# A change to a kernel

A Trainium2 kernel in Tile. Each change is traced through the code before it is run; then its result is given, and at the end why.

## The inputs

From the reference program:

~~~python
D_MODEL = 1024
BATCH = 1
SEQ = 1024
DEPTH = 1
D_MIX = D_MODEL
CONV_WIDTH = D_MIX // 2
ATTN_WIDTH = D_MIX - CONV_WIDTH
DIFF_HEAD_DIM = 64
N_DIFF_HEADS = ATTN_WIDTH // (2 * DIFF_HEAD_DIM)
ROT_DIM = DIFF_HEAD_DIM // 4
ROPE_THETA = 500000.0
CONV_KERNEL = 31
D_FF = 2816
Q_BLOCK = 128
N_SUBLAYERS = 3
N_MOD = 3 * N_SUBLAYERS
IN_COLS = 2 * CONV_WIDTH + 3 * ATTN_WIDTH
ALPHA = (2.0 * DEPTH) ** 0.25
BETA = (8.0 * DEPTH) ** -0.25
LN_EPS = 1e-5
kernel_name = "hybrid_conformer_diffattn_macaron_deepnorm_adaln"
_first_inputs = setup_inputs
_narrow_inputs = setup_inputs
~~~

The reference program's inputs, by name, type and shape:

~~~text
x: float32 [1, 1024, 1024]
c: float32 [1, 1024]
w_ada: float32 [1, 1024, 9216]
b_ada: float32 [1, 9216]
ffn1_w_in: float32 [1, 1024, 5632]
ffn1_w_out: float32 [1, 2816, 1024]
ln1_g: float32 [1, 1024]
ln1_b: float32 [1, 1024]
mix_w_in: float32 [1, 1024, 2560]
conv_w: float32 [1, 31, 512]
conv_b: float32 [1, 512]
conv_ln_g: float32 [1, 512]
conv_ln_b: float32 [1, 512]
lambda_q1: float32 [1, 64]
lambda_k1: float32 [1, 64]
lambda_q2: float32 [1, 64]
lambda_k2: float32 [1, 64]
subln_g: float32 [1, 128]
mix_w_out: float32 [1, 1024, 1024]
ln2_g: float32 [1, 1024]
ln2_b: float32 [1, 1024]
ffn2_w_in: float32 [1, 1024, 5632]
ffn2_w_out: float32 [1, 2816, 1024]
ln3_g: float32 [1, 1024]
ln3_b: float32 [1, 1024]
~~~

## The kernel

This version passes the check below. Parts that the changes do not touch are left out, as marked.

~~~python
import concourse.bass as bass
import concourse.tile as tile
from concourse import mybir
from concourse._compat import with_exitstack
from concourse.masks import make_identity
F32 = mybir.dt.float32
F32R = mybir.dt.float32r
I32 = mybir.dt.int32
AF = mybir.ActivationFunctionType
ALU = mybir.AluOpType
AX = mybir.AxisListType
PSUM = bass.MemoryType.PSUM
P = 128
T = 1024
NT = T // P
D = 1024
KD = D // P
FF = 2816
NJ = FF // P
NK = NJ // 2
H = 512
ALPHA = 2.0 ** 0.25
EPS = 1e-5
LAM_INIT = 0.2
HEAP = 30
STAGGER = 7
XB = 8
WO = 4
TM = 2
XA, XD = 18, 1
XS = [((2, 1, 3, 6, 5, 7, 4)[i // NK], i % NK) for i in [XA + XD * t for t in range(4)] + [4 * NK + 2 + 2 * t for t in range(4)]]
KPOST = (2, 5)
QS = "001"
MSEQ = "m5 G0 f0 r0V f1 d5 r1G !m6 f2 r2V f3 d6 r3G m7 d7 F0 !X0GV x0V | !Y0VG p01 p02 s0GV y0V F2 G1 t0V F1 s1VV t1G s2VV p11 !F3 !X1GV s3VV b0 t2V t3V u0GV b1 v0V u1GG v1V b2 b3 !p12 Y1GG u3VV u2GV v2V v3V x1V !p06 y1G p05 !p16 !p07 p15 !p03 !p17 p04 W0 p13 !p14"
OY = 3
ST = 5
CL = 30
CF = 3
AHEAD = 4
LATE = 0
SEQ = "a0 M03 w0 x0 G0 a1 H0d x1 R0VGVGV M12 x2 a2 H1 M24 S0 g0 a3 R1VGVGG H2 g1 x3 R2VGVGG M33 H3d R3VVVGV g2 g3"
@with_exitstack
def layer_kernel(ctx, tc, a, out):
    nc = tc.nc
    V, S, G, PE, SY = nc.vector, nc.scalar, nc.gpsimd, nc.tensor, nc.sync
    const = ctx.enter_context(tc.tile_pool(name="const", bufs=1))
    small = ctx.enter_context(tc.tile_pool(name="small", bufs=6))
    heap = ctx.enter_context(tc.tile_pool(name="heap", bufs=1))
    psum = ctx.enter_context(tc.tile_pool(name="psum", bufs=1, space=PSUM))
    dram = ctx.enter_context(tc.tile_pool(name="dram", bufs=1, space=bass.MemoryType.DRAM))
    def pool(name):
        return tc.tile_pool(name=name, bufs=1, reuse_waits="tile")
    def slot(name, shape=(P, 2, H), dt=F32R):
        return heap.tile(list(shape), dt, tag="h", bufs=HEAP, name=name)
    def bank(name, dt=F32):
        return psum.tile([P, H], dt, tag="ps", bufs=4, name=name)
    def wide(name, dt=F32):
        return psum.tile([P, T], dt, tag="sc", bufs=2, name=name)
    def quad(name, odd):
        if odd:
            return [bank(f"{name}{i}") for i in range(4)]
        two = [wide(f"{name}{i}") for i in range(2)]
        return [w[:, h * H : (h + 1) * H] for w in two for h in range(2)]
    c_raw = const.tile([P, KD], F32, name="c_raw")
    SY.dma_start(c_raw, a["c"].rearrange("o (p j) -> (o p) j", j=KD))
    bada_raw = heap.tile([72, T], F32, tag="h", bufs=HEAP, name="bada_raw")[:, 0:P]
    S.dma_start(bada_raw, a["b_ada"].rearrange("o (r p) -> (o r) p", p=P))
    ident = const.tile([P, P], F32, name="ident")
    make_identity(nc, ident)
    ones = const.tile([P, P], F32, name="ones")
    V.memset(ones, 1.0)
    mhalf = const.tile([P, 4], F32, name="mhalf")
    G.memset(mhalf, -0.5)
    c_act = const.tile([P, KD], F32, name="c_act")
    S.activation(c_act, c_raw, AF.Silu)
    bada = const.tile([P, 72], F32, name="bada")
# ... lines 77 to 79 left out
    ident_r = const.tile([P, P], F32R, name="ident_r")
    vec = const.tile([P, 45], F32, name="vec")
    sub_g = const.tile([P, 1], F32, name="sub_g")
    convw = const.tile([P, 4, 32], F32, name="convw")
    ropec = const.tile([P, NT, 2, 16], F32, name="ropec")
    neg_lam = const.tile([P, 1], F32, name="neg_lam")
    lsum = const.tile([P, 2], F32, name="lsum")
    lexp = const.tile([P, 2], F32, name="lexp")
    def late_consts(wp, tag, bufs):
        vec_raw = wp.tile([45, P], F32, tag=tag, bufs=bufs, name="vec_raw")
        for n, nm in enumerate(("ln1_g", "ln1_b", "ln2_g", "ln2_b")):
            SY.dma_start(vec_raw[8 * n : 8 * n + 8, :], a[nm].rearrange("o (r p) -> (o r) p", p=P))
        for n, nm in enumerate(("conv_b", "conv_ln_g", "conv_ln_b")):
            SY.dma_start(vec_raw[32 + 4 * n : 36 + 4 * n, :], a[nm].rearrange("o (r p) -> (o r) p", p=P))
        SY.dma_start(vec_raw[44:45, :], a["subln_g"])
        cw_raw = wp.tile([31, H], F32, tag=tag, bufs=bufs, name="cw_raw")
        SY.dma_start(cw_raw, a["conv_w"][0])
        cps = bank("consts_ps")
        PE.transpose(cps[:, 0:45], vec_raw, ident[:45, :45])
        V.tensor_copy(vec, cps[:, 0:45])
        cps = bank("convw_ps")
        for i in range(4):
            PE.transpose(cps[:, i * 32 : i * 32 + 31], cw_raw[:, i * P : (i + 1) * P], ident[:31, :31])
        V.tensor_copy(convw[:, :, 0:31], cps[:, 0:P].rearrange("p (i j) -> p i j", i=4)[:, :, 0:31])
        V.tensor_copy(ident_r, ident)
        V.tensor_scalar(sub_g, vec[:, 44:45], 1.0 - LAM_INIT, None, ALU.mult)
        SY.dma_start(ropec, a["rope"].rearrange("(t p) e i -> p t e i", p=P))
        lraw = wp.tile([P, 4, 64], F32, tag=tag, bufs=bufs, name="lraw")
        for n, nm in enumerate(("lambda_q1", "lambda_k1", "lambda_q2", "lambda_k2")):
            SY.dma_start(lraw[:, n], a[nm].partition_broadcast(P))
        V.tensor_tensor(lraw[:, 0], lraw[:, 0], lraw[:, 1], ALU.mult)
        V.tensor_tensor(lraw[:, 2], lraw[:, 2], lraw[:, 3], ALU.mult)
        V.tensor_reduce(lsum[:, 0:1], lraw[:, 0], axis=AX.X, op=ALU.add)
        V.tensor_reduce(lsum[:, 1:2], lraw[:, 2], axis=AX.X, op=ALU.add)
    def bcol(s, m):
        return bada[:, (s * 3 + m) * KD : (s * 3 + m + 1) * KD]
    def lncol(n):
        return vec[:, 8 * n : 8 * n + 8]
    def split(hi, lo, x, eng=V):
        a = S.copy(hi, x)
        b = eng.tensor_tensor(lo, x, hi.bitcast(F32), ALU.subtract)
        return a.ins, b.ins
    w_ada = a["w_ada"][0].rearrange("(p j) n -> p j n", j=KD)
    def ada_acc(raws, acc):
        n = 0
        for raw in raws:
            for jj in range(raw.shape[1]):
                if n == 0:
                    V.tensor_scalar(acc, raw[:, jj], c_act[:, 0:1], None, ALU.mult)
                else:
                    V.scalar_tensor_tensor(acc, raw[:, jj], c_act[:, n : n + 1], acc, ALU.mult, ALU.add)
                n += 1
    def ada_chunk(wp, take, s, m, half):
        col = (s * 3 + m) * D + half * H
        acc = wp.tile([P, H], F32, tag="ada_acc", bufs=1, name=f"ada{s}{m}{half}")
        raws = []
        for q in range(4):
            raw = take(f"adaw{s}{m}{half}{q}")
            SY.dma_start(raw, w_ada[:, 2 * q : 2 * q + 2, col : col + H])
            raws.append(raw)
        ada_acc(raws, acc)
        return acc
    mods = {}
    def ada_cols(wp, take, s, m, half):
        if half == 0:
            mods[s, m] = const.tile([P, KD], F32, name=f"mod{s}{m}")
        acc = ada_chunk(wp, take, s, m, half)
        def rest():
            ps = bank(f"adac{s}{m}{half}")
            for i in range(4):
                PE.matmul(ps[:, i : i + 1], lhsT=acc[:, i * P : (i + 1) * P], rhs=ones[:, 0:1], start=True, stop=True)
            hs = slice(4 * half, 4 * half + 4)
            V.tensor_tensor(mods[s, m][:, hs], ps[:, 0:4], bcol(s, m)[:, hs], ALU.add)
        return rest
    def ada_gate(wp, take, s, w, g, half):
        if half == 0:
            SY.dma_start(g, a["b_ada"][:, (s * 3 + 2) * D : (s * 3 + 3) * D].partition_broadcast(P))
        acc = ada_chunk(wp, take, s, 2, half)
        def rest():
            ps = bank(f"adag{s}{half}")
            PE.matmul(ps, lhsT=ones, rhs=acc, start=True, stop=True)
            sl = g[:, half * H : (half + 1) * H]
            V.tensor_scalar(sl, sl, w, w, ALU.mult, ALU.add)
            V.scalar_tensor_tensor(sl, ps, w, sl, ALU.mult, ALU.add)
        return rest
    def raw_slot(name):
        return slot(name, dt=F32)
    def ln_affine(s):
        A = const.tile([P, KD], F32, name=f"A{s}")
        B = const.tile([P, KD], F32, name=f"B{s}")
        shift, scale = mods[s, 0], mods[s, 1]
        V.tensor_scalar(scale, scale, 1.0, None, ALU.add)
        V.tensor_tensor(A, scale, lncol(2 * (s - 1)), ALU.mult)
        V.tensor_tensor(B, scale, lncol(2 * (s - 1) + 1), ALU.mult)
        V.tensor_tensor(B, B, shift, ALU.add)
        return A, B
    def rstd_of(var, eps, name):
        v = small.tile([P, 1], F32, tag="rs_v", bufs=4, name=f"rv_{name}")
        V.tensor_scalar(v, var, eps, None, ALU.add)
        r = small.tile([P, 1], F32, tag="rs_r", bufs=4, name=f"rr_{name}")
        G.tensor_tensor(r, v, mhalf[:, 0:1], ALU.pow)
        return r
    def tile_stats(x, name):
        st = small.tile([P, 2, 6], F32, tag="ln_st", bufs=4, name=f"st_{name}")
        for i in range(2):
            V.bn_stats(st[:, i], x[:, i * H : (i + 1) * H])
        mv = small.tile([P, 2], F32, tag="ln_mv", bufs=4, name=f"mv_{name}")
        V.bn_aggr(mv, st.rearrange("p n s -> p (n s)"))
        return mv
    def norm_tile(x, name):
        mv = tile_stats(x, name)
        r = rstd_of(mv[:, 1:2], EPS, name)
        nm = small.tile([P, 1], F32, tag="ln_nm", bufs=4, name=f"nm_{name}")
        last = V.tensor_scalar(nm, mv[:, 0:1], -1.0, r, ALU.mult, ALU.mult)
        S.activation(x, x, AF.Identity, bias=nm, scale=r)
        return last.ins
    def row_bcast(nm, wp=None):
        t = wp.tile([P, D], F32, name=f"row_{nm}") if wp else slot(f"row_{nm}", (P, D), F32)
        SY.dma_start(t, a[nm].partition_broadcast(P))
        return t
    def affine(x, g, b, eng=G):
        eng.tensor_tensor(x, x, g, ALU.mult)
        eng.tensor_tensor(x, x, b, ALU.add)
    def transpose4(name, srcs):
        ps = bank(name)
        for i, x in enumerate(srcs):
            PE.transpose(ps[:, i * P : (i + 1) * P], x, ident)
        return ps
    def h_of(dst, ps, A, B, k):
        S.activation(dst, ps, AF.Identity, bias=B[:, k : k + 1], scale=A[:, k : k + 1])
    def right_first(name, ops, hb, eng=V):
        hi, lo = slot(f"{name}bh"), slot(f"{name}bl")
        split(hi, lo, hb, eng)
        ops["B11"].append((hi[:, 0], lo[:, 0]))
        ops["B21"].append((hi[:, 1], lo[:, 1]))
    def right_second(name, ops, hb, hc, eng=G, lo=V):
        t12 = slot(f"{name}t12", dt=F32)
        eng.tensor_tensor(t12[:, 0], hc[:, 0], hb[:, 0], ALU.subtract)
        eng.tensor_tensor(t12[:, 1], hc[:, 1], t12[:, 0], ALU.subtract)
        right_t(name, ops, 1, t12, lo)
        return t12
    def right_third(name, ops, hb, hc, t12, eng=G, lo=V):
        t34 = slot(f"{name}t34", dt=F32)
        eng.tensor_tensor(t34[:, 0], hc[:, 1], hc[:, 0], ALU.subtract)
        eng.tensor_tensor(t34[:, 1], hb[:, 1], t12[:, 1], ALU.subtract)
        if len(ops["B22"]) <= len(ops["T3"]):
            right_b22(name, ops, hc)
        return right_t(name, ops, 3, t34, lo)
    def right_b22(name, ops, hc):
        b22 = slot(f"{name}b22")
        split(b22[:, 0], b22[:, 1], hc[:, 1])
        ops["B22"].append((b22[:, 0], b22[:, 1]))
    def right_t(name, ops, n, t, lo_eng=V):
        hi, lo = slot(f"{name}t{n}h"), slot(f"{name}t{n}l")
        last = split(hi, lo, t, lo_eng)
        for e in range(2):
            ops[f"T{n + e}"].append((hi[:, e], lo[:, e]))
        return last
    def new_ops():
        return {n: [] for n in ("B11", "B21", "B22", "T1", "T2", "T3", "T4")}
    TAGS = {
        "ra": ([P, 3, 4, P], 2), "r4": ([P, 4, 4, P], 2), "mw": ([P, 2, H], 2), "rb": ([P, 4, P], 2), "ah": ([P, 3, 4, P], 2), "al": ([P, 3, 4, P], 2),
        "sf": ([P, 2, 4, P], 2), "sh": ([P, 2, 4, P], 3), "sl": ([P, 2, 4, P], 3), "gf": ([P, T], 2),
    }
    def in_tags(wp, order):
        for tag in order.split():
            shape, bufs = TAGS[tag]
            wp.tile(shape, F32, tag=tag, bufs=bufs, name=f"{tag}_")
    raw_pool = {}
    def in_load(wp, s, w_in, j):
        rp = raw_pool.get(s, wp)
        if s == 0:
            r4 = rp.tile([P, 4, 4, P], F32, tag="r4", bufs=2, name=f"r4{s}_{j}")
            ra, rb = r4[:, 0:3], r4[:, 3]
        else:
            ra = rp.tile([P, 3, 4, P], F32, tag="ra", bufs=2, name=f"ra{s}_{j}")
            rb = rp.tile([P, 4, P], F32, tag="rb", bufs=2, name=f"rb{s}_{j}")
            r4 = None
        ke = w_in.rearrange("(k e p) n -> p e k n", e=2, p=P)
        k1, k2 = ke[:, 0], ke[:, 1]
        g, u = slice(j * P, (j + 1) * P), slice(FF + j * P, FF + (j + 1) * P)
        for dst, src in ((ra[:, 0], k1[:, :, g]), (ra[:, 1], k2[:, :, g]), (rb, k1[:, :, u]), (ra[:, 2], k2[:, :, u])):
            SY.dma_start(dst, src)
        return ra, rb, r4
    def in_gate(wp, s, j, raws):
        ra, _, _ = raws
        ah = wp.tile([P, 3, 4, P], F32R, tag="ah", bufs=2, name=f"ah{s}_{j}")
        al = wp.tile([P, 3, 4, P], F32R, tag="al", bufs=2, name=f"al{s}_{j}")
        split(ah, al, ra)
        return {n: (ah[:, i], al[:, i]) for i, n in enumerate(("A11", "A12", "A22"))}
    def in_sums(wp, s, j, raws, left, eng=V, order=(0, 1)):
        ra, rb, r4 = raws
        if s == 2 and order == (0, 1) and j in (1, 2):
            eng = G
        if s == 0:
# ... lines 275 to 281 left out
        else:
            sf = [wp.tile([P, 2, 4, P], F32, tag="sf", bufs=2, name=f"sf{s}_{j}_{i}") for i in range(2)]
# ... lines 284 to 287 left out
        for i in order:
            sh = wp.tile([P, 2, 4, P], F32R, tag="sh", bufs=3, name=f"sh{s}_{j}_{i}")
            sl = wp.tile([P, 2, 4, P], F32R, tag="sl", bufs=3, name=f"sl{s}_{j}_{i}")
            split(sh, sl, r4[:, i::2] if s == 0 else sf[i])
            for e in range(2):
                n = 2 * i + (1 - e if s == 0 else e) + 1
                left[f"S{n}"] = (sh[:, e], sl[:, e])
    def in_weights(wp, s, w_in, j):
        raws = in_load(wp, s, w_in, j)
        left = in_gate(wp, s, j, raws)
        in_sums(wp, s, j, raws, left, V)
        return left
    def product(ps, left, right, ks=range(4), more=False):
        wh, wl = left
        for k in ks:
            xh, xl = right[k]
            for n, (w, x) in enumerate(((wh, xh), (wh, xl), (wl, xh))):
                pe_last[:] = [PE.matmul(
                    ps, lhsT=w[:, k], rhs=x, start=k == 0 and n == 0 and not more, stop=k == 3 and n == 2,
                    skip_group_check=more,
                ).ins]
# ... lines 309 to 313 left out
    def flush():
        while late:
            late.pop(0)()
    def in_steps(wp, s, j, L, ops, gd, begun={}):
        q = G if j >= NJ - 1 else SY
        k, odd = divmod(j, 2)
        cp = {}
        def store(n, x):
            late.append(lambda: q.dma_start(gd[n][k], x))
        def temp(n):
            cp[n] = wp.tile([P, H], F32, tag="cp", bufs=5, name=f"{n}_{s}_{j}")
            return cp[n]
        def prod(left, right, ps=None):
            if left in begun:
                return begun[left]
            more = ps is not None
            ps = ps if more else bank(f"fi{s}_{j}{left}")
            product(ps, L[left], ops[right], more=more)
            return ps
        c0 = c1 = None
        apart = "S2" in begun
        def p1():
            nonlocal c0, c1
            cp["a"] = prod("A11", "B11")
            S.copy(temp("p1"), cp["a"])
            flush()
            gf = wp.tile([P, T], F32, tag="gf", bufs=2, name=f"gf{s}_{j}")
            c0, c1 = gf[:, 0:H], gf[:, H:T]
        def p2():
            V.tensor_tensor(c0, prod("A12", "B21"), cp["p1"], ALU.add)
            S.activation(c0, c0, AF.Silu)
        def p6():
            cp["a"] = prod("S2", "T2", cp["a"])
            if apart:
                V.tensor_tensor(temp("u2"), cp["a"], cp["p1"], ALU.add)
            else:
                S.copy(temp("u2"), cp["a"])
        def p5():
            cp["b"] = prod("S1", "T1")
            S.copy(temp("p5"), cp["b"])
            if apart:
                V.tensor_tensor(cp["p5"], cp["p5"], cp["p1"], ALU.add)
        def p7():
            V.tensor_tensor(cp["p5"], prod("S3", "T3", cp["a"]), cp["p5"], ALU.add)
        def p3():
            V.tensor_tensor(c1, prod("S4", "B22", cp["b"]), cp["u2"], ALU.add)
            pace["S"] = S.activation(c1, c1, AF.Silu).ins
            second()
        def p3_first():
            cp["b"] = prod("S4", "B22")
            S.copy(temp("p5"), cp["b"])
        def p5_last():
            prod("S1", "T1", cp["b"])
            V.tensor_tensor(cp["p5"], cp["b"], cp["p5"], ALU.subtract)
            V.tensor_tensor(c1, cp["b"], cp["u2"], ALU.add)
            S.activation(c1, c1, AF.Silu)
        def p7_last():
            p7()
            second()
        def second():
            V.tensor_tensor(c1, c1, cp["p5"], ALU.mult)
            if odd:
                b0, b1 = even.pop(k)
                flush()
                store(4, c1)
                s1 = temp("s1")
                V.tensor_tensor(s1, b1, c1, ALU.add)
                store(5, s1)
                V.tensor_tensor(b1, b0, b1, ALU.subtract)
                store(7, b1)
                V.tensor_tensor(b0, s1, b0, ALU.subtract)
                store(6, b0)
                cp["s2"] = b0
        def p4():
            c21 = prod("A22", "T4", cp["a"])
            if apart:
                V.tensor_tensor(cp["p1"], c21, cp["p1"], ALU.add)
                c21 = cp["p1"]
            pace["V"] = V.tensor_tensor(c0, c0, c21, ALU.mult).ins
            if odd:
                store(2, c0)
                V.tensor_tensor(temp("s4"), c0, cp["s2"], ALU.subtract)
                store(3, cp["s4"])
            else:
                store(1, c0)
                even[k] = c0, c1
        return {1: p1, 2: p2, 3: p3, 4: p4, 5: p5, 6: p6, 7: p7, 13: p3_first, 15: p5_last, 17: p7_last}
    def in_phase(s, wp, w_in, w_out, ops, early, hook):
        left, right, wb = begun_out[s] = {}, {}, {}
        def out_ahead(k):
            raw, wb[k] = slot(f"gw{s}{k}", dt=F32), slot(f"wb{s}{k}", dt=F32)
            SY.dma_start(raw[:, 0], gd[2][k])
            SY.dma_start(wb[k][:, 1], w_out[(2 * k + 1) * P : (2 * k + 2) * P, 0:H])
            g, w = slot(f"gl{s}2{k}"), slot(f"wr{s}2{k}")
            split(g[:, 0], g[:, 1], raw[:, 0])
            split(w[:, 0], w[:, 1], wb[k][:, 1])
            left[2, k], right[2, k] = g, w
        gd = {
            n: [dram.tile([P, H], F32, tag=f"gd{s}{n}", bufs=NK, name=f"gd{s}{n}_{k}") for k in range(NK)]
            for n in range(1, 8)
        }
        L, begun, mid = early(wp, s, w_in, ops)
        st = [in_steps(wp, s, j, L[j], ops, gd, begun[j]) for j in range(2)]
        if mid:
            L = mid(st)
        else:
            for n in (1, 2, 6, 5, 7):
                st[0][n]()
            L = in_weights(wp, s, w_in, 2)
            for j, n in ((0, 3), (0, 4), (1, 1), (1, 2), (1, 6), (1, 5), (1, 7), (1, 3), (1, 4)):
                st[j][n]()
        hook(1)
        for j in range(2, NJ):
            st = in_steps(wp, s, j, L, ops, gd)
            if j + 1 < NJ:
                L = in_weights(wp, s, w_in, j + 1)
            for n in (1, 2, 6, 5, 7, 3, 4):
                st[n]()
                if j == NJ - 1:
                    for jj in {2: (0,), 5: (1, 2)}.get(n, ()):
                        out_ahead(jj)
            hook(j)
        flush()
        return gd
    def out_phase(s, wp, w_out, gd, gate, xs, done, after):
        wp.tile([P, H], F32, tag="gr", bufs=4, name="gr_")
        wp.tile([P, 2, H], F32R, tag="wo", bufs=WO + 2 * (s == 2), name="wo_")
        for tag, bufs in (("tmp", 2), ("pu", 4), ("pv", 4)):
            wp.tile([P, H], F32, tag=tag, bufs=bufs, name=f"{tag}_")
        wp.tile([P, D], F32, tag="x", bufs=XB, name="x_")
        left, right, wb = begun_out[s]
        wa = {}
        g_row = []
        lower, upper = slice(0, H), slice(H, D)
        def w_load(dst, k, e, cols):
            SY.dma_start(dst, w_out[(2 * k + e) * P : (2 * k + e + 1) * P, cols])
        def prep(n, k):
            if (n, k) in left:
                return
            raw = wp.tile([P, H], F32, tag="gr", bufs=4, name=f"gr{s}{n}{k}")
            SY.dma_start(raw, gd[n][k])
            if n == 2:
                wb[k] = slot(f"wb{s}{k}", dt=F32)
                w_load(wb[k][:, 1], k, 1, lower)
            elif n == 1:
                wa[k] = slot(f"wa{s}{k}", dt=F32)
                w_load(wa[k][:, 0], k, 0, lower)
                w_load(wb[k][:, 0], k, 0, upper)
            elif n == 3:
                w_load(wa[k][:, 1], k, 1, upper)
            left[n, k] = slot(f"gl{s}{n}{k}")
            split(left[n, k][:, 0], left[n, k][:, 1], raw)
            if n == 6:
                src = wp.tile([P, H], F32, tag="tmp", bufs=2, name=f"t2_{s}{k}")
                V.tensor_tensor(src, wa[k][:, 1], wa[k][:, 0], ALU.subtract)
                V.tensor_tensor(wb[k][:, 1], wb[k][:, 1], src, ALU.subtract)
            else:
                src = wa[k][:, int(n == 3)] if n in (1, 3, 5) else wb[k][:, int(n != 7)]
            name = f"wr{s}{n}{k}"
            if n == 4 and k % 2 == 0:
                right[n, k] = slot(name)
            else:
                right[n, k] = wp.tile([P, 2, H], F32R, tag="wo", bufs=WO + 2 * (s == 2), name=name)
            split(right[n, k][:, 0], right[n, k][:, 1], src)
            if n == 1:
                V.tensor_tensor(wa[k][:, 0], wb[k][:, 0], wa[k][:, 0], ALU.subtract)
            elif n == 5:
                V.tensor_tensor(wb[k][:, 0], wa[k][:, 1], wb[k][:, 0], ALU.subtract)
        def mm(ps, n, k, t):
            ts_ = slice(t * P, (t + 1) * P)
            g, w = left[n, k], right[n, k]
            for i, (x, y) in enumerate(((0, 0), (0, 1), (1, 0))):
                PE.matmul(
                    ps, lhsT=g[:, x, ts_], rhs=w[:, y], start=n in (1, 2, 3) and k == i == 0,
                    stop=k == NK - 1 and i == 2, skip_group_check=n not in (1, 2, 3),
                )
        def residual(t, ds_, y):
            x = xs(t)[:, ds_]
            V.scalar_tensor_tensor(x, x, ALPHA, y, ALU.mult, ALU.add)
        def gated(y, a, ds_):
            V.tensor_tensor(y, a, g_row[0][:, ds_], ALU.mult)
        pu, pv = {}, {}
        work, urgent = [], []
        def evac(n, t, ps):
            if n in (2, 6):
                pu[t] = wp.tile([P, H], F32, tag="pu", bufs=4, name=f"pu{s}{n}{t}")
                S.copy(pu[t], ps)
            elif n == 3:
                pv[t] = wp.tile([P, H], F32, tag="pv", bufs=4, name=f"pv{s}{t}")
                S.copy(pv[t], ps)
            elif n == 1:
                def left_upper():
                    V.tensor_tensor(pu[t], ps, pu[t], ALU.add)
                    gated(pu[t], pu[t], lower)
                    residual(t, lower, pu[t])
                work.append(left_upper)
            elif n == 5:
                def right_upper():
                    V.tensor_tensor(pv[t], ps, pv[t], ALU.subtract)
                    V.tensor_tensor(pu[t], ps, pu[t], ALU.add)
                def right_rest():
                    gated(pu[t], pu[t], upper)
                    residual(t, upper, pu[t])
# ... lines 517 to 519 left out
                def right_lower():
                    gated(pv[t], pv[t], upper)
                    residual(4 + t, upper, pv[t])
                work.append(right_lower)
            else:
                y = wp.tile([P, H], F32, tag="tmp", bufs=2, name=f"ev{s}{t}")
# ... lines 526 to 532 left out
        for i, (n, k) in enumerate(steps):
# ... lines 534 to 548 left out
            if k < cut:
                for t in range(4):
                    mm(pss[t], n, k, t)
                if n == 4 and 0 <= k - LATE < KD:
                    after(0, k - LATE)
                for _ in range(1 + (len(work) > NK - 1 - k)):
# ... lines 555 to 562 left out
            if n == 2:
                g_row.append(wp.tile([P, D], F32, name=f"gate{s}"))
# ... lines 565 to 573 left out
    rows = tc.alloc_tile_pool(name="rows", bufs=1, reuse_waits="tile", side="right")
    x_in = a["x"][0]
    mix_in = a["mix_w_in"][0]
    mwi = [dram.tile([D, 2, H], F32, name=f"mwi{g}", tag="mwi", bufs=3) for g in range(3)]
    mwo = [dram.tile([P, 2, 2, H], F32, name=f"mwo{j}", tag="mwo", bufs=8) for j in range(8)]
    with pool("p1a") as wp:
        in_tags(wp, "r4 ah al mw sh sl")
        ops = new_ops()
        A0 = const.tile([P, KD], F32, name="A0")
        B0 = const.tile([P, KD], F32, name="B0")
        def first_ada(kk):
            raws = []
            for m in range(2):
                for q in range(2):
                    name = f"ada0_{kk}_{m}{q}"
                    if kk == 0 or kk == 3 and m == 1:
                        raw = slot(name, (P, 4, 256), F32)
                    else:
                        raw = wp.tile([P, 4, 256], F32, tag="sl" if q else "sh", bufs=3, name=name)
                    SY.dma_start(raw, w_ada[:, 4 * q : 4 * q + 4, m * D + kk * 256 : m * D + (kk + 1) * 256])
                    raws.append(raw)
            return raws
        def first_x(kk):
            cols = slice(kk * 256, (kk + 1) * 256)
            xc = []
            for half in range(2):
                x = slot(f"xc{kk}_{half}", (P, 4, 256), F32)
                SY.dma_start(x, x_in[half * H : (half + 1) * H, cols].rearrange("(t p) n -> p t n", p=P))
                xc.append(x)
            return xc
        def first_mod(kk, raws, n):
            ps = wide(f"ada0p{kk}")
            if n:
                acc = wp.tile([P, 2, 256], F32, tag="ada_acc", bufs=1, name=f"ada0a{kk}")
# ... lines 608 to 632 left out
        def first_t(kk, xc, half):
            ps = wide(f"hT0_{kk}_{half}")
            for e in range(2):
                for i in range(4):
                    o = e * H + i * P
                    PE.transpose(ps[:, o : o + P], xc[half][:, i, e * P : (e + 1) * P], ident)
            return ps
        def first_h(kk, ps, half, HD):
            h = slot(f"h0_{kk}_{half}", dt=F32)
            k = 2 * kk
            h_of(h[:, 0], ps[:, 0:H], A0, B0, k)
            if HD:
                V.tensor_scalar(h[:, 1], ps[:, H:T], A0[:, k + 1 : k + 2], B0[:, k + 1 : k + 2], ALU.mult, ALU.add)
            else:
                h_of(h[:, 1], ps[:, H:T], A0, B0, k + 1)
            return h
# ... lines 649 to 652 left out
            def go(k):
                for left, right in order:
                    if left not in begun:
                        begun[left] = bank(f"fi{s}_0{left}")
                    product(begun[left], L0[left], ops[right], (k,))
            for tok in SEQ.split():
                c, k, v = tok[0], int(tok[1]), tok[2:]
                if c == "a":
                    ada[k] = first_ada(k)
                elif c == "x":
                    xs_[k] = first_x(k)
                elif c == "w":
                    w.append(in_load(wp, s, w_in, 0))
                elif c == "G":
                    L0.update(in_gate(wp, s, 0, w[0]))
                elif c == "S":
                    in_sums(wp, s, 0, w[0], L0, G if v else V)
                elif c == "M":
                    first_mod(k, ada[k], int(v))
                elif c == "H":
                    for half in range(2):
                        hs[k, half] = first_h(k, first_t(k, xs_[k], half), half, v == "d")
                elif c == "R":
                    e = [{"V": V, "G": G}[n] for n in v]
                    right_first(f"r0_{k}", ops, hs[k, 0], e[0])
                    t12 = right_second(f"r0_{k}", ops, hs[k, 0], hs[k, 1], e[1], e[2])
                    last = right_third(f"r0_{k}", ops, hs[k, 0], hs[k, 1], t12, e[3], e[4])
                elif c == "g":
                    go(k)
            raws = in_load(wp, s, w_in, 1)
            with tc.issue_after(last[0]), tc.issue_after(last[1]):
                L1 = in_gate(wp, s, 1, raws)
                in_sums(wp, s, 1, raws, L1)
            return [L0, L1], (begun, {}), None
        cols_at = (2, 4, 6, 8, 10, 11, 13, 14)
        gate_at = (16, 18)
        gate1_at = (3, 5)
        todo = {}
        loaded = []
        def mix_load():
            src, *rest = units.pop(0)
            t = wp.tile([P, 2, H], F32, tag="mw", bufs=2, name="mw")
            G.dma_start(t[:, 0], src)
            loaded.append((t, *rest))
        def mix_part():
            t, dst, *hs = loaded.pop(0)
            with tc.issue_after(pace["V"]), tc.issue_after(pace["S"]):
                if hs:
                    V.tensor_tensor(t[:, 0], t[:, 0], mods["gate1"][:, hs[0]], ALU.mult)
                S.copy(t[:, 1].bitcast(F32R), t[:, 0])
                V.tensor_tensor(t[:, 0].bitcast(F32R), t[:, 0], t[:, 1], ALU.subtract)
            G.dma_start(dst, t)
        units = []
        for g in (1, 0, 2):
            for k in range(KD):
                ks = slice(k * P, (k + 1) * P)
                units.append((mix_in[ks, (g + 2) * H : (g + 3) * H], mwi[g][ks]))
        for j in range(8):
            for h in range(2):
                hs = slice(h * H, (h + 1) * H)
                units.append((a["mix_w_out"][0, j * P : (j + 1) * P, hs], mwo[j][:, h], hs))
        def hook(j):
            if j in gate1_at:
                n = gate1_at.index(j)
                if n == 0:
                    mods["gate1"] = rows.tile([P, D], F32, tag="gate1", name="gate1")
                todo[j + 1] = ada_gate(wp, raw_slot, 1, 1.0, mods["gate1"], n)
            if j == 7:
                late_consts(wp, "r4", 2)
            if j in cols_at:
                n = cols_at.index(j)
                todo[j + 1] = ada_cols(wp, raw_slot, 1 + n // 4, n // 2 % 2, n % 2)
            if j in gate_at:
                n = gate_at.index(j)
                if n == 0:
                    mods["gate0"] = slot("gate0", (P, D), F32)
                todo[j + 2] = ada_gate(wp, raw_slot, 0, 0.5, mods["gate0"], n)
            if j in todo:
                todo.pop(j)()
            while loaded:
                mix_part()
            for _ in range(2):
                if units:
                    mix_load()
        gd = in_phase(0, wp, a["ffn1_w_in"][0], a["ffn1_w_out"][0], ops, early, hook)
    spill1 = [dram.tile([P, D], F32, name=f"spill1_{t}", tag="spill1", bufs=NT) for t in range(NT)]
    hm = [[None, None] for _ in range(KD)]
    with pool("p1b") as wp:
        A1, B1 = ln_affine(1)
        xt = {}
        got = set()
        def xs(t):
            if t not in got:
                got.add(t)
                if t not in xt:
                    xt[t] = wp.tile([P, D], F32, tag="x", bufs=XB, name=f"x0_{t}")
                SY.dma_start(xt[t], x_in[t * P : (t + 1) * P, :])
            return xt[t]
        pre = []
        def load_glu(wp, i, th, tl, nb, tr, nr):
            ws = []
            for kh in range(2):
                raw = wp.tile([P, 4, 2 * P], F32, tag=tr, bufs=nr, name=f"glur{i}{kh}")
                src = mix_in[kh * H : (kh + 1) * H, :].rearrange("(k p) n -> p k n", p=P)
                SY.dma_start(raw[:, :, 0:P], src[:, :, i * P : (i + 1) * P])
                SY.dma_start(raw[:, :, P : 2 * P], src[:, :, H + i * P : H + (i + 1) * P])
                if th:
                    hi = wp.tile([P, 4, 2 * P], F32R, tag=th, bufs=nb, name=f"gluh{i}{kh}")
                    lo = wp.tile([P, 4, 2 * P], F32R, tag=tl, bufs=nb, name=f"glul{i}{kh}")
                else:
                    hi, lo = slot(f"gluh{i}{kh}", (P, 4, 2 * P)), slot(f"glul{i}{kh}", (P, 4, 2 * P))
                split(hi, lo, raw)
                ws.append((hi, lo))
            return ws
        def done(t):
            norm_tile(xt[t], f"1_{t}")
            if t == 4:
                pre.extend(load_glu(wp, 0, None, None, 0, "ar", 2))
        def after(half, k):
            ps = transpose4(f"hT1_{k}_{half}", [xt[4 * half + i][:, k * P : (k + 1) * P] for i in range(4)])
            h = wp.tile([P, H], F32, tag="tmp", bufs=2, name=f"h1_{k}_{half}")
            h_of(h, ps, A1, B1, k)
            hm[k][half] = slot(f"hm{k}{half}")
            G.tensor_scalar(hm[k][half][:, 0], h, 1.0, 0.0, ALU.mult, ALU.add)
            V.tensor_tensor(hm[k][half][:, 1], h, hm[k][half][:, 0].bitcast(F32), ALU.subtract)
        out_phase(0, wp, a["ffn1_w_out"][0], gd, mods["gate0"], xs, done, after)
        pre2 = load_glu(wp, 1, None, None, 0, "ar", 2)
        rows1 = row_bcast("ln1_g"), row_bcast("ln1_b")
        for t in range(NT):
            affine(xt[t], *rows1, V)
            SY.dma_start(spill1[t], xt[t])
    mxb = tc.alloc_tile_pool(name="mxb", bufs=1, reuse_waits="tile", side="right")
    qfp = tc.alloc_tile_pool(name="qfp", bufs=1, reuse_waits="tile", side="right")
    cacc = mxb.tile([P, 4, T], F32, name="cacc")
    qf = []
    with pool("mproj") as wp:
        us, sig = [], []
        for i in range(4):
            ws = (pre, pre2)[i] if i < 2 else load_glu(wp, i, "whi", "wlo", 4, "raw", 3)
            q = quad(f"glu{i}", i % 2)
            for hs in ((0,), (1,)) if i == 0 else ((0, 1),):
                for k in range(KD):
                    wh, wl = (w[:, k % 4] for w in ws[k // 4])
                    for n, (w, x) in enumerate(((wh, 0), (wh, 1), (wl, 0))):
                        for m in range(2):
                            for h in hs:
                                PE.matmul(
                                    q[2 * m + h], lhsT=w[:, m * P : (m + 1) * P], rhs=hm[k][h][:, x],
                                    start=k == 0 and n == 0, stop=k == KD - 1 and n == 2,
                                )
            u = slot(f"u{i}", (P, T), F32)
            for h in range(2):
                gs = wp.tile([P, H], F32, tag="gs", bufs=2, name=f"sg{i}_{h}")
# ... lines 806 to 808 left out
        def conv_tile(i):
            u, acc = us[i], cacc[:, i]
            V.tensor_scalar(acc, u, convw[:, i, 15:16], vec[:, 32 + i : 33 + i], ALU.mult, ALU.add)
            for jj in range(31):
                sh = jj - 15
                if sh == 0:
                    continue
                lo_t, hi_t = max(0, -sh), min(T, T - sh)
                V.scalar_tensor_tensor(
                    acc[:, lo_t:hi_t], u[:, lo_t + sh : hi_t + sh], convw[:, i, jj : jj + 1], acc[:, lo_t:hi_t],
                    ALU.mult, ALU.add,
                )
        with tc.high_priority(offset=-100000):
# ... lines 822 to 824 left out
        def proj_tok(name, col, evac, post=None, mid={}):
            ws = []
            for q in range(4):
                hi = wp.tile([P, 2, H], F32R, tag="whi", bufs=4, name=f"{name}h{q}")
                lo = wp.tile([P, 2, H], F32R, tag="wlo", bufs=4, name=f"{name}l{q}")
# ... lines 830 to 833 left out
            for half in range(2):
                pss = quad(f"{name}p{half}", half)
                for k in range(KD):
                    hk = hm[k][half]
                    wh, wl = (w[:, k % 2] for w in ws[k // 2])
                    for t in range(4):
                        ts_ = slice(t * P, (t + 1) * P)
                        for n, (x, w) in enumerate(((0, wh), (0, wl), (1, wh))):
                            PE.matmul(
                                pss[t], lhsT=hk[:, x, ts_], rhs=w, start=k == 0 and n == 0, stop=k == KD - 1 and n == 2
                            )
                    if k in posts:
                        posts.pop(k)()
                    if half == 1 and k in mid:
                        mid[k]()
                for t in range(4):
# ... lines 850 to 853 left out
        def rope(x, t, name):
            c = wp.tile([P, 8, 16], F32, tag="rc", bufs=2, name=f"rc{name}{t}")
            s_ = wp.tile([P, 8, 16], F32, tag="rs", bufs=2, name=f"rs{name}{t}")
            sn = ropec[:, t : t + 1, 1]
            G.tensor_tensor(c, x[:, :, 0:16], ropec[:, t : t + 1, 0, :].to_broadcast([P, 8, 16]), ALU.mult)
            G.tensor_tensor(s_[:, :, 0:8], x[:, :, 8:16], sn[:, :, 0:8].to_broadcast([P, 8, 8]), ALU.mult)
            G.tensor_tensor(s_[:, :, 8:16], x[:, :, 0:8], sn[:, :, 8:16].to_broadcast([P, 8, 8]), ALU.mult)
            G.tensor_tensor(x[:, :, 0:16], c, s_, ALU.add)
        kf = {}
        kst = []
        def k_evac(t, ps):
            kf[t] = qfp.tile([P, 8, 64], F32, tag="qf", bufs=NT, name=f"kf{t}")
            S.copy(kf[t], ps.rearrange("p (m d) -> p m d", m=8))
            rope(kf[t], t, "k")
        def k_post(t):
# ... lines 869 to 871 left out
            for e in range(2):
                khl.append(wp.tile([P, 8, 2, 64], F32R, tag="khl", bufs=2, name=f"khl{t + e}"))
# ... lines 874 to 883 left out
        def q_evac(t, ps):
            qf.append(qfp.tile([P, 8, 64], F32, tag="qf", bufs=NT, name=f"qf{t}"))
            S.mul(qf[t], ps.rearrange("p (m d) -> p m d", m=8), 0.125)
            rope(qf[t], t, "q")
# ... lines 888 to 892 left out
        def q_stack(t, wp=None):
            if wp:
                qh = wp.tile([P, 8, 2, 64], F32R, tag="qh", bufs=2, name=f"qh{t}")
                ql = wp.tile([P, 8, 2, 64], F32R, tag="ql", bufs=2, name=f"ql{t}")
# ... lines 897 to 903 left out
            for nm, q in (("h", qh), ("l", ql)):
                yield
                if wp:
                    st = wp.tile([P, 8, P], F32R, tag=f"qT{nm}", bufs=2, name=f"qT{nm}{t}")
# ... lines 908 to 917 left out
        def scores(i):
            t, h = divmod(i, 4)
            qTh, qTl = qT[t]
            sm = small.tile([P, 2], F32, tag="sm", name=f"sm{i}")
            p = []
            for e in range(2):
# ... lines 924 to 929 left out
                mx_ = small.tile([P, 1], F32, tag="mx", name=f"mx{i}{e}")
# ... lines 931 to 935 left out
        def attn_first(k):
            if k == 2:
                with tc.issue_after(sig[-1]):
                    S.activation(lexp, lsum, AF.Exp)
                V.tensor_tensor(neg_lam, lexp[:, 1:2], lexp[:, 0:1], ALU.subtract)
                V.tensor_scalar(neg_lam, neg_lam, -LAM_INIT, None, ALU.add)
                for _ in q_stack(0):
                    pass
            if k == 4:
                scores(0)
        proj_tok("v", 4 * H, lambda t, ps: S.copy(vf[t], ps), mid={k: lambda k=k: attn_first(k) for k in (2, 4)})
    mo_w, mo_x = {}, {}
    def out_weights(j):
        mo_w[j] = slot(f"moh{j}", (P, D)), slot(f"mol{j}", (P, D))
        for w, x in zip(mo_w[j], (1, 0)):
            SY.dma_start(w.bitcast(F32).rearrange("p (h n) -> p h n", h=2), mwo[j][:, :, x])
    def out_feats(j):
        mo_x[j] = slot(f"fh{j}", (P, T)), slot(f"fl{j}", (P, T))
        split(*mo_x[j], cacc[:, j] if j < 4 else featA[j - 4])
    with pool("mattn") as wp:
# ... lines 956 to 958 left out
        def step(n):
            for _ in range(n):
                if chains and next(chains[0], "end") == "end":
                    chains.pop(0)
        def combine(i):
            sm, (p0, p1) = st1.pop(i)
            r = small.tile([P, 2], F32, tag="r2", name=f"r2{i}")
            V.reciprocal(r, sm)
            c = small.tile([P, 1], F32, tag="c1", name=f"c1{i}")
# ... lines 968 to 975 left out
        def flip(i):
            p0, r = st3[i]
            aT = slot(f"aT{i}", (P, 8, P), F32)
            for k4 in range(2):
                ps = transpose4(f"aT{i}{k4}", [p0[:, k * P : (k + 1) * P] for k in range(4 * k4, 4 * k4 + 4)])
                (S.copy if k4 == 0 else V.tensor_copy)(aT[:, 4 * k4 : 4 * k4 + 4], ps.rearrange("p (k q) -> p k q", k=4))
            st3[i] = (aT, r)
        def av(i):
# ... lines 984 to 988 left out
            if h == 0:
                if t < NT - 1:
                    o = wp.tile([P, 4, P], F32, tag="oall", bufs=3, name=f"o{t}")
                else:
                    o = slot(f"o{t}", (P, 8, P), F32)[:, 0:4]
                oall[t] = o, small.tile([P, 4], F32, tag="ss", bufs=3, name=f"ss{t}")
            o, ss = oall[t]
            S.activation(o[:, h], ps[:, 0:P], AF.Copy, scale=r[:, 0:1])
            sq = wp.tile([P, P], F32, tag="sq", bufs=2, name=f"sq{i}")
# ... lines 998 to 1000 left out
        def finish(t):
# ... lines 1002 to 1004 left out
            r = small.tile([P, 4], F32, tag="r4", bufs=3, name=f"r4{t}")
# ... lines 1006 to 1015 left out
        def conv_flip(t):
            half = t // 4
            if t % 4 == 0:
                cstat[half] = small.tile([P, 4, 2], F32, tag="cmv", bufs=2, name=f"cmv{half}")
            blk = cacc[:, :, t * P : (t + 1) * P]
            ps = transpose4(f"cT{t}", [blk[:, i] for i in range(4)])
            st = small.tile([P, 6], F32, tag="cst", bufs=2, name=f"cst{t}")
            V.bn_stats(st, ps)
            V.bn_aggr(cstat[half][:, t % 4], st)
            S.copy(blk, ps.rearrange("p (i q) -> p i q", i=4))
            if t % 4 == 3:
                chains.append(conv_stat(half))
        def conv_stat(half):
            mv = cstat[half]
            v = small.tile([P, 4], F32, tag="cv", bufs=2, name=f"cv{half}")
            V.tensor_scalar(v, mv[:, :, 1], EPS, None, ALU.add)
            yield
            r = small.tile([P, 4], F32, tag="cr", bufs=2, name=f"cr{half}")
# ... lines 1034 to 1036 left out
            nm = small.tile([P, 4], F32, tag="cnm", bufs=2, name=f"cnm{half}")
# ... lines 1038 to 1042 left out
        def conv_back(half, i):
            assert cstat[half] is None
            hs = slice(half * H, (half + 1) * H)
            ps = transpose4(f"cB{half}{i}", [cacc[:, i, (4 * half + t) * P : (4 * half + t + 1) * P] for t in range(4)])
            S.activation(cacc[:, i, hs], ps, AF.Silu, bias=vec[:, 40 + i : 41 + i], scale=vec[:, 36 + i : 37 + i])
# ... lines 1048 to 1050 left out
        NI = 4 * NT
# ... lines 1052 to 1071 left out
        for c in "f 00 01 10 11 b a 20 21 30 31".split():
            if c[0] in "0123":
                conv_back(int(c[1]), int(c[0]))
                if c[1] == "1" and c[0] < "2":
                    out_feats(int(c[0]))
            elif c == "f":
# ... lines 1078 to 1087 left out
    spill2 = [dram.tile([P, D], F32, name=f"spill2_{t}", tag="spill2", bufs=NT) for t in range(NT)]
    spill3 = [dram.tile([P, D], F32, name=f"spill3_{t}", tag="spill3", bufs=NT) for t in range(NT)]
# ... lines 1090 to 1092 left out
    TENG = (V, G)
    with pool("p3a") as wp:
# ... lines 1095 to 1097 left out
        for t in range(NT):
            tag = ("sf", "sf", "sh", "sl", "sh", "sl", "sh", "sl")[t]
            x1.append(wp.tile([P, D], F32, tag=tag, bufs=TAGS[tag][1], name=f"x1_{t}"))
            SY.dma_start(x1[t], spill1[t])
        lastn = []
        def done2(t):
            lastn.append(norm_tile(x1[t], f"2_{t}"))
            G.dma_start(spill2[t], x1[t])
        def flip2(half, kk, dst):
            dst[kk] = slot(f"h2{half}{kk}", dt=F32)
            ps = wide(f"hT2_{kk}_{half}")
            for e in range(2):
                for i in range(4):
                    o, k = e * H + i * P, 2 * kk + e
                    last = PE.transpose(ps[:, o : o + P], x1[4 * half + i][:, k * P : (k + 1) * P], ident)
            for e in range(2):
                h_of(dst[kk][:, e], ps[:, e * H : (e + 1) * H], A2, B2, 2 * kk + e)
            return last.ins
        groups = ((0, 1), (2, 3), (4, 5, 6, 7))
        def prepare(c):
            for j in groups[c]:
                if j not in mo_w:
                    out_weights(j)
                out_feats(j)
# ... lines 1122 to 1143 left out
        def play(st, tokens):
            n3 = {t[-2]: t[-1] for t in reversed(tokens) if t.lstrip("!")[0] == "p" and t[-1] in "35"}
            for tok in tokens:
                if tok[0] == "!":
                    with tc.issue_after((lastn if tok[1] in "XY" else pe_last)[-1]):
                        token(st, tok[1:], n3)
                else:
                    token(st, tok, n3)
        def token(st, tok, n3):
# ... lines 1153 to 1181 left out
            elif c in "XY":
                ra, rb, _ = raws[k]
                i = int(c == "Y")
                sf = sums[k, i] = wp.tile([P, 2, 4, P], F32, tag="sf", bufs=2, name=f"sf2_{k}_{i}")
# ... lines 1186 to 1191 left out
            elif c in "xy":
                i = int(c == "y")
                sh = wp.tile([P, 2, 4, P], F32R, tag="sh", bufs=3, name=f"sh2_{k}_{i}")
                sl = wp.tile([P, 2, 4, P], F32R, tag="sl", bufs=3, name=f"sl2_{k}_{i}")
# ... lines 1196 to 1198 left out
            elif c == "p":
                n = int(tok[2])
                st[k][n + 10 if n3[tok[1]] == "3" and n in (3, 5, 7) else n]()
            elif c == "W":
                left.append(in_weights(wp, 2, a["ffn2_w_in"][0], 2))
        for c in range(len(groups)):
            last = c == len(groups) - 1
            for t in range(5 if last else NT):
                mout(c, t)
                if c == 0 and t == 3:
                    step(100)
                if not last and t == 3:
                    with tc.issue_after(evac[0]):
                        prepare(c + 1)
                    if c == 0:
                        mxb.release()
                        raw_pool[2] = tc.alloc_tile_pool(name="p3r", bufs=1, reuse_waits="tile", side="right")
                if c == 1 and t == 0:
                    raws = [in_load(wp, 2, a["ffn2_w_in"][0], j) for j in range(2)]
                if last:
# ... lines 1219 to 1222 left out
        def residual_tile(t):
            if t == 0:
                rows2.extend((row_bcast("ln2_g"), row_bcast("ln2_b")))
            x = raw_pool[2].tile([P, 3, 4, P], F32, tag="ra", bufs=2, name=f"x2a_{t}")
            x = x.rearrange("p a b c -> p (a b c)")[:, 0:D]
            SY.dma_start(x, spill2[t])
            affine(x, *rows2, V)
            SY.dma_start(spill3[t], x)
            if t == NT - 1:
                rows2.clear()
        def hook2(j):
            if 1 < j < NT + 2:
                residual_tile(j - 2)
            if j in (10, 13):
                if j == 10:
                    mods["gate2"] = rows.tile([P, D], F32, tag="gate1", name="gate2")
                todo2[j + 2] = ada_gate(wp, raw_slot, 2, 0.5, mods["gate2"], (j - 10) // 3)
            if j in todo2:
                todo2.pop(j)()
        def early2(wp, s, w_in, ops):
            return left, ({}, {}), mid
        def mid(st):
            play(st, then)
            return left[2]
        gd = in_phase(2, wp, a["ffn2_w_in"][0], a["ffn2_w_out"][0], ops, early2, hook2)
    raw_pool[2].release()
    with pool("p3b") as wp:
# ... lines 1250 to 1252 left out
        def xs2(t):
            if t not in got2:
                got2.add(t)
                if t not in xt2:
                    xt2[t] = wp.tile([P, D], F32, tag="x", bufs=XB, name=f"x2_{t}")
                SY.dma_start(xt2[t], spill3[t])
            return xt2[t]
        def done3(t):
            if not fin:
                fin.extend((row_bcast("ln3_g"), row_bcast("ln3_b")))
            rows_ = out[t * P : (t + 1) * P, :]
            x = xt2[t]
            mv = tile_stats(x, f"3_{t}")
            r = rstd_of(mv[:, 1:2], EPS, f"3_{t}")
            V.scalar_tensor_tensor(x, x, mv[:, 0:1], fin[0], ALU.subtract, ALU.mult)
            for h in range(2):
                hs = slice(h * H, (h + 1) * H)
                V.scalar_tensor_tensor(x[:, hs], x[:, hs], r, fin[1][:, hs], ALU.mult, ALU.add)
                (SY, S)[h].dma_start(rows_[:, hs], x[:, hs])
        out_phase(2, wp, a["ffn2_w_out"][0], gd, mods["gate2"], xs2, done3, lambda half, k: None)
    rows.release()
_INS = [
# ... lines 1275 to 1278 left out
_OUTS = [((1, 1024, 1024), "float32")]
def kernel(**inputs):
# ... lines 1281 to 1292 left out
    for name in _INS:
        arr = _np.ascontiguousarray(inputs[name])
        arrays[f"in_{name}_dram"] = arr
        args[name] = nc.dram_tensor(
# ... lines 1297 to 1299 left out
    o = nc.dram_tensor("out_0_dram", shape, _mybir.dt.from_np(_np.dtype(dtype)), kind="ExternalOutput").ap()
# ... lines 1301 to 1305 left out
~~~

## The check

Each version is built for the chip and then run in the instruction-level simulator with its race detector on. The run must end, and the outputs must be finite and agree with the reference within bounds. A version can fail by a data race, a semaphore race, a deadlock, NaN or inf, wrong values, a read of memory that it has not written, or a refusal by the build. The simulator fills memory that was never written with NaN and refuses most reads of bytes that still belong to an earlier tile. Tile gives a tile its slot at its first write; tiles of one tag take their slots in the order in which the code first writes them, while other ready work may be reordered; a deadlock over slots is found when the kernel is built. The race detector takes semaphore waits and drains, with what follows from them, as order. Queue order serves between TensorE's matmuls and transposes, except in the row-tile case below; on another engine it does not order a compute instruction's write after an earlier compute instruction's read, whatever the distance. It also counts as data races, when nothing orders them, two engines on one PSUM bank and 32-partition quadrant, reads included; two matmuls from different row tiles of one tiling mode into one bank and quadrant; and two Pool instructions in which different Q7 cores both read or both write the same 16 partitions, the cores being counted from each operand's start partition. A wait on an engine's compute instruction covers its earlier compute instructions. Most reads of SBUF or PSUM bytes last written under another tensor's name are refused, padding included.

## Change 1, to the kernel above

~~~diff
--- before.py
+++ after.py
@@ -717,8 +717,8 @@
                 if n == 0:
                     mods["gate1"] = rows.tile([P, D], F32, tag="gate1", name="gate1")
                 todo[j + 1] = ada_gate(wp, raw_slot, 1, 1.0, mods["gate1"], n)
-            if j == 7:
-                late_consts(wp, "r4", 2)
+            if j == 12:
+                late_consts(wp, "ada_acc", 1)
             if j in cols_at:
                 n = cols_at.index(j)
                 todo[j + 1] = ada_cols(wp, raw_slot, 1 + n // 4, n // 2 % 2, n % 2)
~~~

### Trace

1. The diff has one hunk, in `hook(j)` of pool "p1a". The call `late_consts(wp, "r4", 2)` at j == 7 becomes `late_consts(wp, "ada_acc", 1)` at j == 12. It touches the staging tiles `vec_raw` [45, P], `cw_raw` [31, H] and `lraw` [P, 4, 64], which move from tag "r4" (2 slots) to tag "ada_acc" (1 slot). It also moves the writes of `vec`, `convw`, `ident_r`, `sub_g`, `ropec` and `lsum`, and two banks of tag "ps".

2. Shapes and space. Tag "ada_acc" already holds `acc` [P, H] F32, 2048 bytes a partition, and [P, 2, 256] F32, also 2048, both with `bufs=1`, which agrees with the new argument. `vec_raw` needs 512 bytes, `cw_raw` 2048 and `lraw` 1024. The slot does not grow. Tag "r4" is still sized by [P, 4, 4, P] from `in_load`. Engines and dtypes are as before, so no operand becomes illegal.

3. Are the constants now written too late? `hook` runs for j = 1..21. Printed readers of `vec` outside `late_consts`: `ln_affine(1)` in "p1b", `conv_tile`, `conv_back`. `convw` and `ropec` are read in "mproj", `lsum` in `attn_first`. All come after `in_phase(0, ...)` returns. Inside `hook`, `ada_cols` reads `bada`, `ones` and `c_act`, which `late_consts` does not write. The readers of `ident_r` and `sub_g` are not printed; parts of early, first_mod and q_stack are left out. Between j = 7 and j = 12 only `in_steps`, `in_weights`, `out_ahead`-free steps and `hook` run, and none names them. The later call is early enough.

4. Who holds the single "ada_acc" slot, trip by trip? `gate1_at = (3, 5)`, `cols_at = (2, 4, 6, 8, 10, 11, 13, 14)`, `gate_at = (16, 18)`.
- j = 2: `ada_cols` writes `acc`, `todo[3]` is its `rest`.
- j = 3: `ada_gate` writes a new `acc` before `todo.pop(3)()` reads the old one. The new writes are VectorE ops that wait for the slot; once accumulated, the old `acc` is read only by `PE.matmul(..., lhsT=acc[...])`, which does not depend on the new tile. The passing kernel therefore relies on that matmul being scheduled ahead of the blocked writes, which fits "other ready work may be reordered".
- j = 11: n = 5, `ada_cols(…, 2, 0, 1)` writes `acc` "ada201", `todo[12]` is set.
- j = 12: not in `cols_at`; `late_consts` is traced, then `todo.pop(12)()`.
- j = 13: n = 6, a new `acc`.

5. Does `vec_raw` deadlock against "ada201"? The first write `SY.dma_start(vec_raw[8 * n : 8 * n + 8, :], ...)` needs the slot, which is freed after the four matmuls of `rest`. Those need `bank("adac201")` of tag "ps". Tiles of one tag are first written in code order, and the code writes "consts_ps" and "convw_ps" inside `late_consts`, before "adac201". "consts_ps" is first written by `PE.transpose(cps[:, 0:45], vec_raw, ident[:45, :45])`, which reads `vec_raw`.

6. The same question for the passing pattern at j = 3. There `ada_gate` allocates no bank before `todo.pop(3)()`: `bank(f"adag{s}{half}")` lies in its own `rest`, traced at j = 4 after "adac100". So no "ps" tile that depends on the blocked `acc` precedes the bank that frees the slot. At j = 11 likewise "adac200" comes before "adac201". The passing kernel has no cycle; j = 12 differs.

7. The cycle at j = 12, closed by hand. `vec_raw` waits for the slot held by "ada201". "ada201" is released after the matmuls into "adac201". "adac201" is first written after "consts_ps" in tag order. "consts_ps" is first written by a transpose that reads `vec_raw`. Four "ps" slots do not help, since the order of first writes binds, not the count. The cycle holds on every schedule.

8. Within `late_consts` alone, would one slot suffice? Order in the tag: `vec_raw`, `cw_raw`, `lraw`. `cw_raw` waits for the transpose of `vec_raw`, `lraw` for the four transposes of `cw_raw`. The banks are in the matching order, "consts_ps" then "convw_ps". That chain is serial and acyclic, so the fault comes from the pending `todo[12]`, not from the three tiles.

9. Stale bytes: `vec_raw` rows 0..31, 32..43 and 44 are all written by DMA, `cw_raw` whole, `lraw[:, 0..3]` whole, each under its own name before its reads. No unwritten read arises.

10. Weighing. Space, legality, timing of the constants and coverage of the staging tiles all close. The slot cycle of step 7 rests on printed lines and on the rule for first writes within a tag, and it is met at build time, before any simulation. The forecast is a deadlock found when the kernel is built.

Verdict before the run: it deadlocks (chance of passing: 7 in 100).

### Result

The version deadlocked.

~~~text
DeadlockException: Deadlock detected!
Tile gate2_12090 (needed by I-12091, InstDMACopy from kernel.py::156) is waiting for a slot of tag 'gate1' of pool 'rows' (bufs=1); all of that tag's slots are held by gate1_1106.
Tile vec_raw_2513 (needed by I-2514, InstDMACopy from kernel.py::91) is waiting for a slot of tag 'ada_acc' of pool 'p1a' (bufs=1); all of that tag's slots are held by ada201_2352.
Tile adaw2102_2696 (needed by I-2697, InstDMACopy from kernel.py::138) is waiting for a slot of tag 'h' of pool 'heap' (bufs=30); all of that tag's slots are held by adaw2100_2692, adaw2101_2694, r0_0b22_300, r0_0bh_286, r0_0bl_287, r0_0t1h_293, r0_0t1l_294, r0_0t3h_303, r0_0t3l_304, r0_1b22_447, r0_1bh_433, r0_1bl_434, r0_1t1h_440, r0_1t1l_441, r0_1t3h_450, r0_1t3l_451, r0_2b22_508, r0_2bh_494, r0_2bl_495, r0_2t1h_501, r0_2t1l_502, r0_2t3h_511, r0_2t3l_512, r0_3b22_584, r0_3bh_570, r0_3bl_571, r0_3t1h_577, r0_3t1l_578, r0_3t3h_587, r0_3t3l_588.
Tile r40_16_2881 (needed by I-2882, InstDMACopy from kernel.py::262) is waiting for a slot of tag 'r4' of pool 'p1a' (bufs=2); all of that tag's slots are held by r40_14_2561, r40_15_2718.
Tile ah0_15_2723 (needed by I-2725, InstTensorCopy from kernel.py::119) is waiting for a slot of tag 'ah' of pool 'p1a' (bufs=2); all of that tag's slots are held by ah0_13_2390, ah0_14_2566.
Tile sh0_14_1_2578 (needed by I-2580, InstTensorCopy from kernel.py::119) is waiting for a slot of tag 'sh' of pool 'p1a' (bufs=3); all of that tag's slots are held by sh0_13_0_2398, sh0_13_1_2402, sh0_14_0_2574.
Tile mw_2714 (needed by I-2715, InstDMACopy from kernel.py::695) is waiting for a slot of tag 'mw' (without tag= or offset=, a tile's tag is its name) of pool 'p1a' (bufs=2); all of that tag's slots are held by mw_2557, mw_2559.
If the tiles on a line above must be live at the same time, raise bufs= for their tag or give some of them another tag.
  line 1301, in kernel: with _tile.TileContext(nc) as tc:
~~~

## Trying a fix

Steps 5 and 7 found this: `vec_raw_2513`, needed at line 91, waits for tag 'ada_acc' (bufs=1), held by `ada201_2352`. The other lines, from `gate2_12090` to `mw_2714`, fit tiles held up behind it. The repair must trace `todo[12]` ahead of `late_consts`.

~~~diff
--- before.py
+++ after.py
@@ -718,6 +718,4 @@
                     mods["gate1"] = rows.tile([P, D], F32, tag="gate1", name="gate1")
                 todo[j + 1] = ada_gate(wp, raw_slot, 1, 1.0, mods["gate1"], n)
-            if j == 12:
-                late_consts(wp, "ada_acc", 1)
             if j in cols_at:
                 n = cols_at.index(j)
@@ -730,4 +728,6 @@
             if j in todo:
                 todo.pop(j)()
+            if j == 12:
+                late_consts(wp, "ada_acc", 1)
             while loaded:
                 mix_part()
~~~

With "adac201" ahead of "consts_ps" in tag "ps", its four matmuls free "ada201" without any constant. Then `vec_raw`, `cw_raw` and `lraw` follow serially, and the accumulator of j == 13 waits only for the two reductions of `lraw`. No slot grows and no heap slot is added. The remaining risk is a left-out reader of `ident_r` or another constant before j == 12, or another slot cycle that the first one hid; both look unlikely. Chance of passing: 90 in 100.

The patched version passed the check.

The run confirms that `late_consts` at j == 12 fits one "ada_acc" slot once `todo[12]` is traced first; the patched version was not run on a chip. The patch cures the fault and gives up no part of the change. "The repair must trace `todo[12]` ahead" is too strong: a tag other than "ada_acc" for the staging tiles would also cut the cycle.

## Why change 1 failed

The check's rule decides: tiles of one tag are first written in code order, however many slots the tag has. At j = 7 the kernel before the change also traced "consts_ps" ahead of the bank of a pending `rest`, the one left by j = 6. It was protected because its staging tiles lay in "r4", so that transpose did not need the slot of "ada_acc". The cycle comes from Tile's slot rule.

On a chip. The build stops while the instructions are being ordered, so no program exists and nothing reaches a chip.

The trace in hindsight. Steps 5 to 7 decided it and hold: the pending `todo[12]`, the single slot, and "consts_ps" ahead of "adac201" in tag "ps". Step 3 rested partly on left-out lines: the readers of `ident_r` and `sub_g` are not printed. The patched version also calls `late_consts` at j == 12, which settles for the simulator that the constants come early enough. It bears out step 8 as well: one slot serves the three staging tiles when no `rest` is pending. The trace named no second fault, and the run showed none.

To carry over. When staging tiles move into a tag whose slots may all be held by tiles that deferred callbacks have yet to read (here one slot), check whether the moved code writes a tile of another tag (here a PSUM bank) ahead of the tile that a callback needs, and whether that earlier tile depends on the contested slot.
